# A change to a kernel

A Trainium2 kernel in raw Bass. Each change is traced through the code before it is run; then its result is given, and at the end why.

## The inputs

From the reference program:

~~~python
D_MODEL = 1024
BATCH = 1
SEQ = 256
DEPTH = 2
N_A_LAYERS = DEPTH // 2
N_B_LAYERS = DEPTH - N_A_LAYERS
D_FF = 2816
CONV_WIDTH = 3
N_HEADS = 16
N_KV_GROUPS = 4
HEADS_PER_GROUP = N_HEADS // N_KV_GROUPS
HEAD_DIM = D_MODEL // N_HEADS
N_BRANCH = 3
CMP_BLOCK = 32
CMP_STRIDE = 16
CMP_HIDDEN = 2 * HEAD_DIM
SLC_BLOCK = 64
N_SELECT = 16
WINDOW = 512
Q_BLOCK = 128
N_BUCKETS = 32
MAX_EXACT = N_BUCKETS // 2
MAX_DISTANCE = 4096
EPS = 1e-6
NEG = -1e30
BIG = 1e30
QBLK = 128
NORM_EPS = 1e-6
ROPE_BASE = 10000.0
MAX_POS_OFFSET = 4096
A_HEADS = 8
A_HEAD_DIM = 64
IDX_HEADS = 4
IDX_DIM = 64
DSA_TOPK = 256
A_WIDTH = A_HEADS * A_HEAD_DIM
B_HEADS = 4
B_QK_DIM = 64
B_V_DIM = 128
RET_CHUNK = 128
B_WIDTH = B_HEADS * B_V_DIM
C_HEADS = 4
C_QK_DIM = 64
C_V_DIM = 128
C_WIDTH = C_HEADS * C_V_DIM
D_HEADS = 8
D_NOPE_DIM = 64
D_ROPE_DIM = 32
D_V_DIM = 64
D_Q_LORA = 256
D_KV_LORA = 128
D_WIDTH = D_HEADS * D_V_DIM
EVEN_MIX_WIDTH = A_WIDTH + B_WIDTH
EVEN_IN = sum(EVEN_WIDTHS)
def setup_inputs(seed=0):
    out = dict(first_inputs(seed))
    for name, value in second_inputs(seed + 1).items():
        if name != "x":
            out[name + "_2"] = value
    return out
def setup_inputs(seed=0):
    import zlib
    import numpy as np
    out = dict(_drawn_inputs(seed))
    spreads = {}
    factors = {'ffn2_norm': 3.116,
     'attn_q_norm': 7.746,
     'kv_norm': 5.181,
     'k_norm': 7.448,
     'cmp_pe_k': 4.583,
     'post_norm_2': 3.446,
     'diff_subln_2': 6.727,
     'mla_q_norm_2': 8.0,
     'mla_kv_norm_2': 8.0}
    for name, (base, spread) in spreads.items():
        noise = np.random.default_rng([zlib.crc32(name.encode()), seed]).standard_normal(out[name].shape)
        drawn = base * np.exp(spread * noise) if base else spread * noise
        out[name] = __import__('jax').numpy.asarray(drawn.astype(out[name].dtype))
    for name, factor in factors.items():
        out[name] = (out[name] * factor).astype(out[name].dtype)
    return out
~~~

## The kernel

This version passes the check below. Parts that the changes do not touch are left out, as marked.

~~~python
from contextlib import ExitStack
import numpy as np
import concourse.bass as bass
from concourse import mybir
F32 = mybir.dt.float32
F32R = mybir.dt.float32r
BF16 = mybir.dt.bfloat16
I32 = mybir.dt.int32
ALU = mybir.AluOpType
ACT = mybir.ActivationFunctionType
AX = mybir.AxisListType.X
P = 128
T = 256
D = 1024
KT = D // P
# ... lines 16 to 24 left out
NC = 15
LAM_INIT = 0.8 - 0.6 * float(np.exp(-0.3))
SQRT_D = 0.125
# ... lines 28 to 30 left out
FIRST = 0
C_ID, C_ONE, C_BLK, C_PB, C_PD, C_M, C_DEC, C_FRB, C_FRD, C_PM = (
    0, 128, 256, 384, 512, 640, 1024, 1024 + 4 * 384, 1025 + 4 * 384, 1026 + 4 * 384)
C_W = C_PM + 1
EW = 511
BW = 383
G_FFN1_0, G_FFN1_1, G_MIX_0, G_MIX_1, G_FFN2_0, G_FFN2_1, G_PRE_0, G_PRE_1, G_POST_0, G_POST_1, G_KV = range(11)
# ... lines 38 to 74 left out
def build(nc, a, out):
    ctx = ExitStack()
    with ctx:
# ... lines 78 to 80 left out
        def S(name):
            if name not in sems:
                sems[name] = ctx.enter_context(nc.semaphore(name))
            return sems[name]
        raw_a = sb("raw_a", [P, 2, KT, T])
        raw_b = sb("raw_b", [P, 2, D])
        wah, wal = sb("wah", [P, 2, KT, T], F32R), sb("wal", [P, 2, KT, T], F32R)
# ... lines 88 to 90 left out
        cst = sb("cst", [P, C_W])
# ... lines 92 to 94 left out
        onehot = sb("onehot", [33, 2 * EW])
        rb = sb("rb", [33, 16])
        vecs = arena[:, 11].rearrange("p (a b) -> p a b", a=2)
        par = sb("par", [P, 160])
        gains = par[:, 0:88].rearrange("p (g t) -> p g t", t=KT)
# ... lines 100 to 118 left out
        hnh, hnl = sb("hnh", [P, KT, T], F32R), sb("hnl", [P, KT, T], F32R)
# ... lines 120 to 134 left out
        psum = ctx.enter_context(nc.psum_tensor("psum", [P, 8 * 512], F32))
        bank = [psum[:, 512 * i:512 * (i + 1)] for i in range(8)]
# ... lines 137 to 156 left out
        frow = t384[:, :, :, :].rearrange("p a b c -> p (a b c)")
# ... lines 158 to 178 left out
        MIX = {"nsa": [qT[:, i] for i in range(8)],
# ... lines 180 to 200 left out
            def wait_loaded(self, eng, i=0, u=0, parts=1):
                s = self.slot(u)
                eng.wait_ge(self.loaded[s], self.base[s] + 16 * parts * (1 + u // 2) + 16 * parts * i)
# ... lines 204 to 216 left out
        def staged(eng, n, first, second, middle=lambda: None):
# ... lines 218 to 248 left out
        PARAMS = []
        row = 0
        for w, n in (("ffn1_norm", 16), ("mix_norm", 16), ("ffn2_norm", 16), ("pre_norm_2", 16), ("post_norm_2", 16)):
            PARAMS.append((vecs[row:row + n, 0, :], a[w].rearrange("a (t p) -> (a t) p", p=P)))
            row += n
        PARAMS.append((vecs[80:88, 0, :], a["kv_norm"].rearrange("(t p) -> t p", p=P)))
        PARAMS.append((vecs[88:112, 0, :], a["conv_w"][0].rearrange("w (t p) -> (w t) p", p=P)))
        PARAMS.append((vecs[112:113, 0, :], a["diff_subln_2"]))
        PARAMS.append((vecs[113:115, 0, :], a["mla_q_norm_2"][0].rearrange("(t p) -> t p", p=P)))
        PARAMS.append((vecs[115:116, 0, :], a["mla_kv_norm_2"]))
        for half in range(2):
            c = slice(64 * half, 64 * half + 64)
            PARAMS.append((vecs[116:117, 0, c], a["attn_q_norm"]))
            PARAMS.append((vecs[117:120, 0, c], a["k_norm"]))
            PARAMS.append((w2k[:, c], a["cmp_w2_k"]))
# ... lines 264 to 270 stand in the diff
        block = ctx.enter_context(nc.Block())
        @block.sync
        def _(sp):
            wa, wb = Ring("a"), Ring("b")
            def load_in(f, i, u):
                wa.wait_free(sp, i, u)
                s = wa.slot(u)
                for g in range(2):
                    sp.dma_start(raw_a[:, s, :, g * P:(g + 1) * P], ffn_in[f][:, :, g, bass.ds(i * T + u * P, P)]
                                 ).then_inc(wa.loaded[s], 16)
# ... lines 281 to 283 left out
            def load_ffn(f, extra={}):
# ... lines 285 to 289 left out
                cuts = [0] + sorted(extra) + [FC // 2 - 1]
                for lo, hi in zip(cuts, cuts[1:]):
                    if lo in extra:
                        extra[lo]()
# ... lines 294 to 299 left out
                wa.advance(FC, 2)
                wb.advance(FC)
            def load_conv():
# ... lines 303 to 309 left out
                def load_groups(i, u, j, groups):
                    wa.wait_free(sp, 2 * i, 2 * u + j)
                    s = wa.slot(j)
                    for k, g in enumerate(groups):
                        sp.dma_start(raw_a[:, s, :, k * P:(k + 1) * P],
                                     conv_in[:, :, g, bass.ds(i * T + u * P, P)]).then_inc(wa.loaded[s], 16)
# ... lines 316 to 321 left out
            def load_a(dst, src):
                wa.wait_free(sp)
                s = wa.slot()
                sp.dma_start(dst(s), src).then_inc(wa.loaded[s], 16)
# ... lines 326 to 369 left out
            for j in range(4):
                half, tt = j // 2, j % 2
# ... lines 372 to 381 left out
        def fm(chunk, dst, silu_=False):
# ... lines 383 to 385 left out
        def nat(chunk, col, n, dst, func=ACT.Copy):
# ... lines 387 to 429 left out
        def nsa_duos():
            duos = []
            for pair in range(8):
# ... lines 433 to 437 left out
                duos.append(dict(kind="cmp", q=q, k=[kcT[r, g * NC:(g + 1) * NC] for r in rows],
                                 bias=tcmp[:, :].rearrange("p (i n h) -> p h i n", i=2, h=16)[:, 2 * pair:2 * pair + 2],
                                 scale=SQRT_D, v=[vc[:, g * 64:(g + 1) * 64]] * 2, rows=rows, coef=gate[0],
                                 first=True, last=False, **tile))
                for br in range(2):
                    src = [kT if (g % 2) == half else kS for half in range(2)]
# ... lines 444 to 457 left out
        def odd_duos():
# ... lines 459 to 461 left out
            for h in range(4):
                v = [cv[:, t, h * P:(h + 1) * P] for t in range(2)]
                duos.append(dict(kind="full", q=[cq[r, h] for r in rows], k=[ck[r, h] for r in rows], bias=bias,
                                 scale=SQRT_D, v=[v, v], rows=[slice(0, P)] * 2, coef="lambda", first=True, last=True,
                                 tile=h, unit=h, gate=None))
            for pair in range(4):
                hs = (2 * pair, 2 * pair + 1)
                duos.append(dict(kind="full", q=[q96[0:96, h] for h in hs], k=[k96[0:96, h] for h in hs], bias=bias,
                                 scale=96 ** -0.5, v=[[mv[:, t, h * 64:(h + 1) * 64] for t in range(2)] for h in hs],
# ... lines 471 to 486 left out
        def _(pe):
            wb = Ring("b")
            n = dict(half=0, rn=0, sq=0, sqn=0, pj=0, ffn=0, hid=0, sa=0, ps=0, res=4)
            mm = nc.tensor.matmul
            pe.sem_inc(wb.free, 2)
            def sum_squares(nacc, w, mat, src=None, dst=None):
                src = sqs[:, :] if src is None else src
                dst = bank[6] if dst is None else dst
# ... lines 495 to 503 left out
            def sum_residual():
                pe.wait_ge(S("rt_ready"), n["rn"])
                for j in range(4):
                    n["half"] += 1
                    pe.wait_ge(S("half_ready"), n["half"])
# ... lines 509 to 512 left out
            def sum_folded(tokens=False):
# ... lines 514 to 516 left out
                m = mm(bank[7][:, T:2 * T], one1, sqm[:, 0, :], start=True, stop=True)
                for tt in range(2 if tokens else 0):
                    m = mm(bank[7][:, T - 2 + tt:T - 1 + tt], sqm[:, 0, tt * P:(tt + 1) * P], one1[:, 0:1],
# ... lines 520 to 526 left out
            def mm3(dst, wh, wl, xh, xl, start, stop):
                mm(dst, wh, xh, start=start, stop=False)
                mm(dst, wh, xl, start=False, stop=False)
                return mm(dst, wl, xh, start=False, stop=stop)
            def open_bank(b):
                mm(bank[b][:, :], zero[:, 0:P], zero[:, :], start=True, stop=False)
            def close_bank(b):
                return mm(bank[b][:, :], zero[:, 0:P], zero[:, :], start=False, stop=True)
            def open_acc():
                for b in range(4):
                    mm(bank[b][:, :], zero[:, 0:P], zero[:, :], start=True, stop=False)
            def add_rows(i, u, xh, xl, chunks):
# ... lines 539 to 541 left out
                for o in range(KT):
                    c = slice(o * P, (o + 1) * P)
                    m = mm3(acc(o), wbh[:, s, c], wbl[:, s, c], xh, xl, False,
                            last and o % 2 == 1 and o < KT - 1)
                    if o == KT - 1:
                        m.then_inc(wb.free, 1)
                        if last:
                            mm(acc(o), zero[:, 0:P], zero[:, 0:T], start=False, stop=True
# ... lines 550 to 564 stand in the diff
                            for g in range(2):
                                c = slice(g * P, (g + 1) * P)
                                mm3(b[:, g * T:(g + 1) * T], wah[:, s, k, c], wal[:, s, k, c],
                                    hnh[:, k, :], hnl[:, k, :], False, False)
                        close_bank(at).then_inc(S("gu_ready"), 1)
                        return
                    for g in range(2):
                        c = slice(g * P, (g + 1) * P)
                        for k in range(KT):
                            m = mm3(b[:, g * T:(g + 1) * T], wah[:, s, k, c], wal[:, s, k, c],
                                    hnh[:, k, :], hnl[:, k, :], k == 0, k == KT - 1)
                    m.then_inc(S("gu_ready"), 1)
                def down(i, u):
                    pe.wait_ge(S("hid_ready"), n["ffn"] + u + 3 + 2 * i)
                    hs = (n["hid"] + u) % 2
                    add_rows(i, u, hidh[:, hs, :], hidl[:, hs, :], FC)
                def after_first():
                    if sums:
                        sum_folded()
                    extra()
                    pe.wait_ge(S("res_ready"), n["res"])
                    open_acc()
                    if not sums:
                        pe.wait_ge(S("gs_ready"), n["ffn"] + 3)
                staged(pe, FC, up, down, after_first)
                n["res"] += 4
                for k in ("ffn", "hid", "sa"):
                    n[k] += FC
                wb.advance(FC)
            def conv():
                n["hn"] += 4
                def gates_in(i, u):
                    pe.wait_ge(S("conv_ready"), u + 1 + 2 * i)
                    b = 4 + 2 * (u % 2)
                    if i is FIRST and u == 0:
                        s = n["sa"] % 2
                        pe.wait_ge(S("a_lo"), n["sa"] + 1)
# ... lines 602 to 610 left out
                    for g, dst in enumerate((bank[b][:, 0:T], bank[b][:, T:2 * T], bank[b + 1][:, 0:T])):
# ... lines 612 to 615 left out
                        if g != 1:
                            pe.wait_ge(S("a_lo"), n["sa"] + 2 * u + g // 2 + 1 + 4 * i)
# ... lines 618 to 628 left out
                def after_first():
                    sum_folded()
                    pe.wait_ge(S("res_ready"), n["res"])
# ... lines 632 to 637 left out
            def project(name, between=lambda chunk: None):
                jobs = JOBS[name]
                n["hn"] += 4
                for idx, job in enumerate(jobs):
                    chunk = job["chunk"]
                    pe.wait_ge(S("a_lo"), n["sa"] + chunk + 1)
# ... lines 644 to 648 left out
                    if idx == 0:
# ... lines 650 to 659 left out
                        pe.wait_ge(S("res_ready"), n["res"])
# ... lines 661 to 685 left out
            def attend(name, between=lambda st: None):
                duos = STAGES[name]
                M, d0, u0_ = len(duos), DBASE[name], UBASE[name]
                for st in range(M + LAG + 1):
# ... lines 690 to 707 left out
                    if st >= LAG and st - LAG < M:
# ... lines 709 to 716 left out
                        for i in range(1 if merged else 2):
# ... lines 718 to 722 left out
                            else:
                                pe.transpose(b[0:NC, 0:P], p[:, 0:NC], ident)
                                x = pe.transpose(b[0:NC, P:T], p[:, NC:2 * NC], ident)
                        x.then_inc(S("pt_ready"), 1)
                    if st >= LAG + 1:
# ... lines 728 to 730 left out
                        o, v_, first, last = bank[4 + gu % 2], du["v"], du["first"], du["last"]
                        pt = [ptb[:, 2 * (g % 2) + i] for i in range(2)]
                        pe.wait_ge(S("pt_copied"), g + 1)
                        if first and gu >= 2:
                            pe.wait_ge(S("o_evac"), gu - 1)
                        rows = du["rows"]
                        if du["kind"] == "cmp":
                            for i in range(2):
                                x = mm(o[rows[i], 0:T], v_[i], pt[i][0:NC, 0:T], start=first, stop=last)
                        elif du["coef"] == "lambda":
                            mm(o[:, 0:T], v_[0][0], pt[0][:, 0:T], start=True, stop=False)
                            x = mm(o[:, P:T], v_[0][1], pt[0][:, T:384], start=False, stop=True)
                        else:
                            for i in range(2):
                                mm(o[rows[i], 0:T], v_[i][0], pt[i][:, 0:T], start=first, stop=False)
                            for i in range(2):
# ... lines 747 to 782 stand in the diff
                if c in (3, 5):
                    sum_squares(1, 512, blk1)
            project("kv", kv_between)
            pe.wait_ge(S("cmp_w_loaded"), 32)
            for v in range(2):
                pe.wait_ge(S("blk_ready"), 8 * (v + 1))
                if v == 1:
                    pe.wait_ge(S("rt_ready"), n["rn"])
                for j in range(16):
                    x = mm(bank[7 - v][:, 0:60], w1s[v][:, j, :], blk[:, v, j, :], start=j == 0, stop=j == 15)
                x.then_inc(S("cmp_ready"), 1)
            ffn(sums=False)
            pe.wait_ge(S("hcmp_ready"), 2)
            def q_between(c):
                if c == 0:
                    mm(bank[0][:, 0:60], w2k[:, :], hcmp[:, 0, :], start=True, stop=True)
                    for g in range(4):
                        x = mm(bank[1][0:NC, g * 64:(g + 1) * 64], hcmp[:, 1, g * NC:(g + 1) * NC], w2v[:, :],
# ... lines 801 to 826 left out
            def retention_scores(heads):
                for h in heads:
# ... lines 829 to 834 left out
                    mm(b[:, T:384], k[:, P:T], q[:, P:T], start=True, stop=True).then_inc(S("ret_s"), 1)
# ... lines 836 to 933 left out
            for j in range(4):
                half, tt = j // 2, j % 2
# ... lines 936 to 941 left out
            for half in range(2):
                for t in range(4):
                    pe.wait_ge(S("y_part"), 4 * half + t + 1)
# ... lines 945 to 951 left out
        def _(act):
            link = Link(act, "act_link")
            n = dict(rn=0, pj=0, ffn=0, acc=0)
            wa, wb = Ring("a"), Ring("b")
            n["sa"] = 0
            act.dma_start(cst[:, 0:C_BLK], a["consts"][:, 0:C_BLK]).then_inc(S("const_loaded"), 16)
            for dst, src in PARAMS[:NGAIN]:
                act.dma_start(dst, src).then_inc(S("gains_loaded"), 16)
            def hi_a(parts=1, w=T, i=0, u=0):
                wa.wait_loaded(act, i, u, parts)
                s = (n["sa"] + u) % 2
                act.activation(wah[:, s, :, 0:w], raw_a[:, wa.slot(u), :, 0:w], ACT.Copy).then_inc(S("a_hi"), 1)
            def hi_b(i=0, u=0):
# ... lines 965 to 967 left out
                act.activation(wbh[:, s], raw_b[:, s], ACT.Copy).then_inc(S("b_hi"), 1)
            def hi_first(kind, u):
                if kind == "ffn":
                    hi_a(2, T, 0, u)
                elif kind == "conv":
                    conv_hi(0, 0, u)
                else:
                    hi_a(1, COLS[kind][u][1], 0, u)
            def first_two(kind):
                for u in range(2):
                    hi_first(kind, u)
            def conv_hi(i, u, j):
                s, parts = wa.slot(j), 2 - j
                act.wait_ge(wa.loaded[s], wa.base[s] + 16 * parts * (u + 1) + 32 * parts * i)
                act.activation(wah[:, (n["sa"] + j) % 2, :, 0:parts * P], raw_a[:, s, :, 0:parts * P], ACT.Copy
                               ).then_inc(S("a_hi"), 1)
            def squares(srcs, dst=None):
                dst = sqs[:, :] if dst is None else dst
                at = 0
# ... lines 987 to 991 left out
            def take_root(w, inv, dst=None, used=0, src=None):
                dst = rt if dst is None else dst
                src = bank[6] if src is None else src
# ... lines 995 to 1003 left out
            def root_residual(src, wait):
                act.wait_ge(S("ss_ready"), n["rn"])
                for j in range(4):
                    wait(j)
                    act.activation(sqm[:, 2 * j:2 * j + 2, :].rearrange("p t c -> p (t c)"), src(j), ACT.Square
# ... lines 1009 to 1011 left out
                act.activation(rt[:, 0:T], bank[6][:, 0:T], ACT.Sqrt, bias=eps[:, 0:1], scale=1.0 / D
                               ).then_inc(S("rt_ready"), 1)
                n["rn"] += 1
            def gained(g, j):
                for t in (2 * j, 2 * j + 1):
                    x = act.activation(hnh[:, t, :], hres[:, t, :], ACT.Copy, scale=gains[:, g, t:t + 1])
                x.then_inc(S("gh_ready"), 1)
            def square_residual(j):
                act.activation(sqm[:, 2 * j:2 * j + 2, :].rearrange("p t c -> p (t c)"),
                               hres[:, 2 * j:2 * j + 2, :].rearrange("p t c -> p (t c)"), ACT.Square
                               ).then_inc(S("sqn_ready"), 1)
            def deferred_norm(g):
                act.wait_ge(S("ss_ready"), n["rn"])
                for j in range(4):
                    act.wait_ge(S("res_ready"), 4 * n["res"] + 1 + j)
                    gained(g, j)
                    if j:
                        square_residual(j - 1)
                square_residual(3)
                load_root()
                n["res"] += 1
            def load_root():
                link(act.activation(lut[:, :], eps[:, :], ACT.Sqrt))
            def root_pairs(tokens=False):
                act.wait_ge(S("ss_ready"), n["rn"] + 1)
                act.wait_ge(S("rt_used"), n["rn"])
                lo = 0 if tokens else 2
# ... lines 1039 to 1045 stand in the diff
                    act.wait_ge(S("gs_ready"), n["ffn"] + u + 3 + 2 * i)
                    act.activation(silu[:, gs, :], tmp[:, gs, 0:T], ACT.Silu).then_inc(S("silu_ready"), 1)
                    if more_a:
                        hi_a(2, T, i, u + 2)
                    if last is not None:
                        hi_first(after, last)
                    if more_b:
                        hi_b(i, u + 1)
# ... lines 1054 to 1061 stand in the diff
                    step(c // 2, c % 2, more_a=c > 0 or not sums)
                    if c in tasks:
                        tasks[c]()
                with act.Fori(head // 2, FC // 2 - 1) as i:
                    for u in range(2):
                        step(i, u)
                n["sa"] += FC
                wa.advance(FC, 2)
                step(FC // 2 - 1, 0, False, True, 0)
                step(FC // 2 - 1, 1, False, False, 1)
                n["ffn"] += FC
                wb.advance(FC)
            def conv(after):
# ... lines 1075 to 1092 left out
                n["sa"] += 2 * KT
# ... lines 1094 to 1127 left out
            def attend(name, behind=lambda st: None):
                duos = STAGES[name]
                M, d0 = len(duos), DBASE[name]
                for st in range(M + LAG + 2):
                    if LAG <= st < M + LAG:
# ... lines 1133 to 1136 left out
                        r = slice(2 * (g % 2), 2 * (g % 2) + 2)
                        if duos[st - LAG]["coef"] == "lambda":
                            x = act.activation(ptb[:, 2 * (g % 2), :], bank[6][:, 0:384], ACT.Copy)
                        elif duos[st - LAG]["kind"] == "full":
                            x = act.activation(ptb[:, r, :], two_banks(6, P, 384), ACT.Copy)
                        else:
                            x = act.activation(ptb[0:NC, r, 0:T], two_banks(6, NC, T), ACT.Copy)
                        x.then_inc(S("pt_copied"), 1)
                    if name == "nsa" and st >= LAG + 2 and duos[st - LAG - 2]["last"]:
                        du = duos[st - LAG - 2]
                        act.wait_ge(S("pv_done"), d0 + st - LAG - 1)
                        act.activation(hnh[:, du["tile"], :], bank[4 + du["unit"] % 2][:, 0:T], ACT.Copy
                                       ).then_inc(S("o_hi"), 1)
                    if st < M:
                        g = d0 + st
                        act.wait_ge(S("max_ready"), g + 1)
                        cuts = ((0, T, 1), (T, 384, 0)) if duos[st]["kind"] == "full" else \
                            ((0, NC, 0), (NC, 2 * NC, 1))
                        for m in range(2):
                            r, p = 2 * (g % ND) + m, probs(g)[:, m]
                            for lo, hi, i in cuts:
                                x = act.activation(p[:, lo:hi], p[:, lo:hi], ACT.Exp,
                                                   scale=-1.0 if duos[st]["kind"] == "full" else 1.0,
                                                   bias=nmx[:, r, i:i + 1], accum_out=sm[:, r, i:i + 1])
                        x.then_inc(S("exp_ready"), 1)
# ... lines 1162 to 1174 stand in the diff
            def sines(i):
                act.wait_ge(S("ang_ready"), i + 1)
                act.activation(rope[:, 2 * i, :], angles[i], ACT.Sin, scale=0.5)
                act.activation(rope[:, 2 * i + 1, :], angles[i], ACT.Sin).then_inc(S("sin_ready"), 1)
# ... lines 1179 to 1185 stand in the diff
            hi_first("ffn", 1)
            ffn("kv")
            deferred_norm(G_KV)
            def pair(x, j):
                return [(x[:, 2 * j:2 * j + 2, :].rearrange("p t c -> p (t c)"), 512)]
            def kv_between(c):
                if c in (2, 4):
                    wait_scaled(act, n["pj"])
# ... lines 1194 to 1197 left out
            first_two("ffn")
            act.wait_ge(S("pj_ready"), n["pj"])
            for j in range(4):
                gained(G_FFN1_1, j)
# ... lines 1202 to 1204 left out
            ffn("q", sums=False)
            deferred_norm(G_MIX_1)
            def q_between(c):
                if c == 0:
                    act.wait_ge(S("kc_ready"), 1)
                    act.activation(vc[:, :], bank[1][0:NC, 0:T], ACT.Copy)
                    link(act.activation(kcT[:, :], bank[0][:, 0:60], ACT.Copy))
# ... lines 1212 to 1224 left out
            def even_between(c):
# ... lines 1226 to 1229 left out
                if c in (4, 6):
                    for h in (c - 4, c - 3):
# ... lines 1232 to 1234 left out
                        act.activation(relus[h % 2], bank[h % 2][:, :].rearrange("p (t c) -> p t c", t=2), ACT.Relu,
                                       scale=1.0 / 16).then_inc(S("relu_ready"), 1)
                elif c in (7, 9):
                    for h in ((0, 1) if c == 7 else (2, 3)):
                        act.wait_ge(S("ret_o"), h + 1)
                        act.activation(bqk[:, h, :], bank[6 + h % 2][:, 0:T], ACT.Copy).then_inc(S("ret_out"), 1)
# ... lines 1241 to 1255 left out
            def odd_between(c):
# ... lines 1257 to 1267 left out
                elif c == 5:
                    for j in range(4):
                        act.wait_ge(S("q96_mm"), j + 1)
                        act.activation(q96[0:96, 2 * j:2 * j + 2, :].rearrange("p t c -> p (t c)"),
                                       bank[j][0:96, :], ACT.Copy).then_inc(S("q96_evac"), 1)
                elif c == 6:
                    act.wait_ge(S("mv_mm"), 1)
                    for tt in range(2):
                        act.activation(mv[:, tt, :], bank[6 + tt][:, :], ACT.Copy).then_inc(S("mv_evac"), 1)
                elif c == 7:
                    for j in range(4):
                        act.wait_ge(S("k96_mm"), j + 1)
                        act.activation(k96[0:64, 2 * j:2 * j + 2, :].rearrange("p t c -> p (t c)"),
                                       bank[j][0:64, :], ACT.Copy).then_inc(S("k96_evac"), 1)
# ... lines 1282 to 1293 left out
            for j in (0, 1, 3):
                half, tt = j // 2, j % 2
# ... lines 1296 to 1299 left out
        def _(v):
            link = Link(v, "dve_link")
            n = dict(rn=0, ffn=0, hid=0, acc=0, sa=0, ra=0, gh=0, sqn=0, pj=0)
            v.sem_inc(S("a_free"), 2)
            v.sem_inc(S("hid_ready"), 2)
            v.sem_inc(S("gs_ready"), 2)
            v.sem_inc(S("conv_ready"), 2)
            def inverse_root(w):
                v.wait_ge(S("rt_ready"), n["rn"] + 1)
                link(v.reciprocal(rstd[:, 0:w], rt[:, 0:w]))
                v.sem_inc(S("rt_used"), 1)
                n["rn"] += 1
            def inverse_rms(tokens=False):
# ... lines 1313 to 1315 left out
                v.sem_inc(S("rt_used"), 1)
                if tokens:
                    v.sem_inc(S("rms_ready"), 1)
                n["rn"] += 1
            def lo_a(w=T, i=0, u=0):
                v.wait_ge(S("a_hi"), n["sa"] + u + 1 + 2 * i)
                s = (n["sa"] + u) % 2
                v.tensor_tensor(wal[:, s, :, 0:w], raw_a[:, (n["ra"] + u) % 2, :, 0:w],
                                wah[:, s, :, 0:w].bitcast(F32), ALU.subtract).then_inc(S("a_lo"), 1)
                v.wait_ge(S("a_lo"), n["sa"] + u + 1 + 2 * i)
                v.sem_inc(S("a_free"), 1)
            def lo_first(kind, u):
                lo_a(T if kind == "ffn" else (T, P)[u] if kind == "conv" else COLS[kind][u][1], 0, u)
            def first_two(kind):
                for u in range(2):
                    lo_first(kind, u)
            def gained_lo(g, j):
                n["gh"] += 1
                v.wait_ge(S("gh_ready"), n["gh"])
                for t in (2 * j, 2 * j + 1):
                    x = v.scalar_tensor_tensor(hnl[:, t, :], hres[:, t, :], gains[:, g, t:t + 1],
                                               hnh[:, t, :].bitcast(F32), ALU.mult, ALU.subtract)
                x.then_inc(S("hn_ready"), 1)
# ... lines 1339 to 1376 left out
            def residual(scale, g=None):
                for b in range(4):
# ... lines 1379 to 1381 left out
                    v.scalar_tensor_tensor(h, bank[b][:, :], scale, h, ALU.mult, ALU.add
                                           ).then_inc(S("res_ready"), 1)
# ... lines 1384 to 1388 left out
            def post_residual(g, following=None, last=False):
# ... lines 1390 to 1402 left out
                for j in range(4):
# ... lines 1404 to 1409 left out
                    v.tensor_tensor(h, h, tmp[:, j % 2, :], ALU.add).then_inc(S("res_ready"), 1)
# ... lines 1411 to 1415 left out
            def ffn(after, sums=True, tasks={}):
                if sums:
                    inverse_rms()
                def step(i, u, more=True):
                    hs, gs = (n["hid"] + u) % 2, (n["ffn"] + u) % 2
                    v.wait_ge(S("gu_ready"), n["ffn"] + u + 1 + 2 * i)
                    v.tensor_tensor(tmp[:, gs, :].rearrange("p (g c) -> p g c", g=2),
                                    bank[4 + gs][:, :].rearrange("p (g c) -> p g c", g=2),
                                    rln[:, None, :].to_broadcast([P, 2, T]), ALU.mult).then_inc(S("gs_ready"), 1)
                    v.wait_ge(S("silu_ready"), n["ffn"] + u + 1 + 2 * i)
                    link(v.tensor_tensor(hf[:, hs, :], silu[:, gs, :], tmp[:, gs, T:2 * T], ALU.mult))
                    v.wait_ge(wb_free, WB["n"] + u + 1 + 2 * i)
                    split(hidh[:, hs, :], hidl[:, hs, :], hf[:, hs, :]).then_inc(S("hid_ready"), 1)
                    if more:
                        lo_a(T, i, u + 2)
                head = max(tasks, default=-1) // 2 * 2 + 2
                for c in range(head):
                    step(c // 2, c % 2)
                    if c in tasks:
                        tasks[c]()
                base = link.n - 2 * head
                with v.Fori(head // 2, FC // 2 - 1) as i:
                    for u in range(2):
                        link.n = i * 4 + (base + 2 * u)
                        step(i, u)
                link.n = base + 2 * (FC - 2)
                advance_a(FC)
                step(FC // 2 - 1, 0, False)
                lo_first(after, 0)
                step(FC // 2 - 1, 1, False)
                n["ffn"] += FC
                n["hid"] += FC
                WB["n"] += FC
            wb_free = S("b_free")
            WB = dict(n=0)
            def conv(after):
# ... lines 1452 to 1476 left out
                def lo_conv(i, u, j):
                    at = n["sa"] + 2 * u + j + 1 + 4 * i
                    s, w = (n["sa"] + j) % 2, (2 - j) * P
                    v.wait_ge(S("a_hi"), at)
                    v.tensor_tensor(wal[:, s, :, 0:w], raw_a[:, (n["ra"] + j) % 2, :, 0:w],
                                    wah[:, s, :, 0:w].bitcast(F32), ALU.subtract).then_inc(S("a_lo"), 1)
                    v.wait_ge(S("a_lo"), at)
                    v.sem_inc(S("a_free"), 1)
# ... lines 1485 to 1501 left out
            def attend(name, between=lambda st: None, behind=lambda st: None):
# ... lines 1503 to 1505 left out
                for st in range(M + back):
# ... lines 1507 to 1527 left out
                            link(v.scalar_tensor_tensor(p, s_, du["scale"], du["bias"], ALU.mult, ALU.add))
# ... lines 1529 to 1560 left out
                    if st >= back and duos[st - back]["last"]:
                        g, du = d0 + st - back, duos[st - back]
                        tile = du["tile"]
                        dst = MIX[name][tile]
                        v.wait_ge(S("pv_done"), g + 1)
                        src = bank[4 + (u0_ + du["unit"]) % 2][:, 0:T]
                        if name == "nsa":
                            v.wait_ge(S("o_hi"), du["unit"] + 1)
                            x = v.tensor_tensor(hnl[:, tile, :], src, hnh[:, tile, :].bitcast(F32), ALU.subtract)
                        elif du["gate"] is None:
                            x = v.tensor_copy(dst, src)
                        else:
                            if name == "odd":
                                wait_finished(v, PJ["odd"])
                            x = v.tensor_tensor(dst, src, du["gate"], ALU.mult)
                        x.then_inc(S("o_evac"), 1)
                        if name == "nsa":
                            v.wait_ge(S("o_evac"), u0_ + du["unit"] + 1)
                            v.sem_inc(S("tile_ready"), 1)
                        elif name != "odd" or tile >= 4:
                            v.wait_ge(S("o_evac"), u0_ + du["unit"] + 1)
                            split(hnh[:, tile, :], hnl[:, tile, :], dst).then_inc(S("tile_ready"), 1)
                        elif tile % 2:
                            v.wait_ge(S("o_evac"), u0_ + du["unit"] + 1)
                            v.sem_inc(S("c_out"), 1)
                    behind(st)
            def mix_rest(name):
                v.wait_ge(S("b_lo"), WB["n"] + 2 + POOL_LOWS[name])
                for c in range(POOL_LOWS[name], KT):
                    v.wait_ge(S("b_hi"), WB["n"] + c + 1)
                    v.tensor_tensor(wbl[:, c % 2], raw_b[:, c % 2], wbh[:, c % 2].bitcast(F32), ALU.subtract
                                    ).then_inc(S("b_lo"), 1)
                WB["n"] += KT
# ... lines 1594 to 1616 stand in the diff
                link(v.tensor_copy(ang, posi[:, :]))
                link(v.tensor_scalar(ang, ang, cst[:, col:col + 1], None, ALU.mult))
                link(v.tensor_scalar(turn[:, :], ang, 1.0 / (2 * np.pi), MAGIC, ALU.mult, ALU.add))
                link(v.tensor_scalar(turn[:, :], turn[:, :], -MAGIC, None, ALU.add))
                for part in (PI_A, PI_B, PI_C):
                    link(v.scalar_tensor_tensor(ang, turn[:, :], -part, ang, ALU.mult, ALU.add))
                link(v.tensor_scalar(ang, ang, float(np.float32(3.14159)), float(np.float32(-3.14159)),
                                     ALU.min, ALU.max))
                v.sem_inc(S("ang_ready"), 1)
# ... lines 1626 to 1633 left out
            ffn("conv", tasks={1: copy_parameters, 3: first_angle, 4: lambda: reduce_angle(angles[1], C_FRD),
                               6: lambda: cosines(0), 7: lambda: cosines(1)})
            residual(0.5, G_MIX_0)
            lo_first("conv", 1)
            conv("ffn")
            residual(1.0, G_FFN2_0)
            lo_first("ffn", 1)
            ffn("kv")
            residual(0.5, G_KV)
            lo_first("kv", 1)
# ... lines 1644 to 1650 left out
            v.sem_inc(S("kT_ready"), 1)
# ... lines 1652 to 1669 left out
            def late_queries(st):
                if st in (6, 9, 12, 15):
# ... lines 1672 to 1678 left out
                    v.sem_inc(S("late_queries"), 1)
                    if t == 1:
                        v.sem_inc(S("rt_used"), 1)
# ... lines 1682 to 1684 left out
            v.sem_inc(S("nsa_in"), 1)
# ... lines 1686 to 1698 left out
            def index_sums(heads):
                for h in heads:
# ... lines 1701 to 1708 left out
                    v.sem_inc(S("score_done"), 1)
# ... lines 1710 to 1715 left out
            def group_norm(j):
                v.wait_ge(S("rt_ready"), n["rn"] + 1)
                link(v.reciprocal(rstd[:, 0:512], (rt, sqs)[j][:, 0:512]))
                v.sem_inc(S("rt_used"), 1)
# ... lines 1720 to 1738 left out
            def even_between(c):
# ... lines 1740 to 1744 left out
                elif c == 3:
                    rotate(2)
                    rotate(3)
                    v.sem_inc(S("rot_ready"), 1)
# ... lines 1749 to 1761 left out
                elif c == 10:
                    v.wait_ge(S("gn_sum"), 1)
                    for j in range(2):
                        r2 = bqk[:, 2 * j:2 * j + 2, :].rearrange("p t c -> p (t c)")
                        link(v.scalar_tensor_tensor(r2, bank[2 + j][:, :], -1.0 / P, r2, ALU.mult, ALU.add))
                        v.sem_inc(S("gn_centered"), 1)
# ... lines 1768 to 1773 left out
            v.sem_inc(S("dsa_in"), 1)
# ... lines 1775 to 1793 left out
            def odd_between(c):
                if c == 0:
# ... lines 1796 to 1799 left out
                    v.sem_inc(S("lam_in"), 1)
# ... lines 1801 to 1810 left out
                elif c == 4:
                    v.wait_ge(S("dkr_swap"), 1)
                    link(v.tensor_tensor(tmp[r, 0, 0:T], bank[7][r, 0:T], rope[r, 3, :], ALU.mult))
                    v.sem_inc(S("dkr_turned"), 1)
# ... lines 1815 to 1831 left out
            v.sem_inc(S("odd_in"), 1)
            def c_norm(j):
                v.wait_ge(S("rt_ready"), n["rn"] + (1, 2)[j == 0])
                link(v.reciprocal(rstd[:, 0:512], (rt, sqs)[j][:, 0:512]))
                v.sem_inc(S("rt_used"), 1)
# ... lines 1837 to 1841 left out
                t2 = slice(2 * j, 2 * j + 2)
                split(hnh[:, t2, :].rearrange("p t c -> p (t c)"), hnl[:, t2, :].rearrange("p t c -> p (t c)"),
# ... lines 1844 to 1852 left out
        def _(g):
            g.sem_inc(S("b_lo"), 2)
            n = dict(b=0, sa=0)
            def after_first_a(name):
                g.wait_ge(S("a_lo"), n["sa"] + 2)
                n["sa"] += {"ffn": FC, "conv": 2 * KT}[name]
            def lo_b(i=0, u=0):
                g.wait_ge(S("b_hi"), n["b"] + u + 1 + 2 * i)
                s = (n["b"] + u) % 2
                g.tensor_tensor(wbl[:, s], raw_b[:, s], wbh[:, s].bitcast(F32), ALU.subtract
                                ).then_inc(S("b_lo"), 1)
            def rows(chunks_):
                chunks(g, chunks_, lo_b)
                n["b"] += chunks_
# ... lines 1867 to 1872 stand in the diff
            for c in range(FC):
                lo_b(c // 2, c % 2)
                if c == 1:
                    g.wait_ge(S("bias_copied"), 1)
                if c % 2 and c < 16:
                    q = slice(8 * (c - 1), 8 * (c + 1))
                    g.dma_start(fscr[q].rearrange("q h m -> h q m"),
                                frow[0:16, None, 0:BW].to_broadcast([16, 16, BW])).then_inc(S("bias_stored"), 16)
            n["b"] += FC
            after_first_a("conv")
# ... lines 1883 to 1885 left out
            n["sa"] += len(KV_COLS)
# ... lines 1887 to 1890 left out
            g.wait_ge(S("par_ready"), 2)
            for w in range(2):
                for gr in range(4):
                    for b in range(2):
                        src = raw if gr % 2 == b else raws
                        r = slice(64 * b, 64 * b + 64)
                        t = src[r, 2 * w + gr // 2]
                        t = bass.AP(t.tensor, t.offset + b, [t.ap[0], [2, 16], [16, NC]])
                        e = pe_kv[r, w, :]
                        e = bass.AP(e.tensor, e.offset, [e.ap[0], [1, 16], [0, NC]])
                        g.tensor_tensor(blk[r, w, :, gr * NC:(gr + 1) * NC], t, e, ALU.add
# ... lines 1902 to 1934 left out
def kernel(**inputs):
# ... lines 1936 to 1938 left out
    consts, onehot = shape_constants()
# ... lines 1940 to 1948 left out
~~~

## The check

Each version is built for the chip and then run in the instruction-level simulator with its race detector on. The run must end, and the outputs must be finite and agree with the reference within bounds. A version can fail by a data race, a semaphore race, a deadlock, NaN or inf, wrong values, a read of memory that it has not written, or a refusal by the build. The simulator fills memory that was never written with NaN and refuses most reads of bytes that still belong to an earlier tile.

## Change 1, to the kernel above

~~~diff
--- before.py
+++ after.py
@@ -264,7 +264,7 @@
         for i, w in enumerate(("cmp_pe_k", "cmp_pe_v")):
             PARAMS.append((vecs[16 * i:16 * i + 16, 1, :], a[w].rearrange("(j b) d -> j (b d)", b=2)))
         PARAMS.append((w2v[:, :], a["cmp_w2_v"]))
-        NPAR, NGAIN = len(PARAMS), 6
+        NPAR, NGAIN = len(PARAMS), 1
         OUT_ORDER = {"nsa": list(range(8)), "even": list(range(8)), "odd": [4, 5, 6, 7, 0, 1, 2, 3]}
         Y_BANK = (4, 5, 7, 6)
         POOL_LOWS = {"nsa": 2, "even": 7, "odd": 6}
@@ -550,15 +550,18 @@
                                ).then_inc(S("acc_ready"), 1)
                     elif last and o % 2:
                         m.then_inc(S("acc_ready"), 1)
-            def ffn(sums=True, extra=lambda: None):
+            def ffn(sums=True, extra=lambda: None, halves=False):
                 n["hn"] += 4
                 def up(i, u):
-                    pe.wait_ge(S("a_lo"), n["sa"] + u + 1 + 2 * i)
+                    if not (halves and i is FIRST and u == 0):
+                        pe.wait_ge(S("a_lo"), n["sa"] + u + 1 + 2 * i)
                     pe.wait_ge(S("gs_ready"), n["ffn"] + u + 1 + 2 * i)
                     s, at = (n["sa"] + u) % 2, 4 + (n["ffn"] + u) % 2
                     b = bank[at]
                     if i is FIRST and u == 0:
                         for k in range(KT):
+                            if halves and k % 4 == 0:
+                                pe.wait_ge(S("first_lo"), k // 4 + 1)
                             wait_hn(k)
                             if k == 0:
                                 open_bank(at)
@@ -747,36 +750,34 @@
                                 x = mm(o[rows[i], P:T], v_[i][1], pt[i][:, T:384], start=False, stop=last)
                         x.then_inc(S("pv_done"), 1)
             pe.wait_ge(S("const_loaded"), 16)
-            pe.wait_ge(S("gains_loaded"), 16 * NGAIN)
-            pe.transpose(bank[6][:, 0:88], vecs[0:88, 0, :], cst[0:88, C_ID:C_ID + 88]).then_inc(S("par_turned"), 1)
-            pe.wait_ge(S("onehot_loaded"), 32)
-            pe.wait_ge(S("rb_one"), 1)
-            mm(bank[7][0:16, 0:EW], rb[:, :], onehot[:, 0:EW], start=True, stop=True).then_inc(S("rows_ready"), 1)
+            pe.wait_ge(S("gains_loaded"), 16)
+            pe.transpose(bank[6][:, 0:16], vecs[0:16, 0, :], cst[0:16, C_ID:C_ID + 16]).then_inc(S("par_turned"), 1)
             pe.wait_ge(S("x_loaded"), 32)
-            pe.wait_ge(S("zero_ready"), 1)
             for j in range(4):
                 for t in range(2):
                     for tt in range(2):
                         x = pe.transpose(bank[j][:, t * T + tt * P:t * T + (tt + 1) * P],
                                          xn[:, tt, (2 * j + t) * P:(2 * j + t + 1) * P], ident)
                 x.then_inc(S("xt_ready"), 1)
-            pe.wait_ge(S("bias_copied"), 1)
-            mm(bank[7][0:16, 0:EW], rb[:, :], onehot[:, EW:2 * EW], start=True, stop=True).then_inc(S("rows_ready"), 1)
+            pe.wait_ge(S("onehot_loaded"), 32)
+            pe.wait_ge(S("rb_one"), 1)
+            mm(bank[7][0:16, 0:EW], rb[:, :], onehot[:, 0:EW], start=True, stop=True).then_inc(S("rows_ready"), 1)
             pe.wait_ge(S("par_ready"), 1)
-            pe.wait_ge(S("turned_rows_copied"), 1)
             for i in range(2):
                 for b in range(NC):
                     at = EW + 224 + P * i - 16 * b
-                    x = pe.transpose(bank[6][:, (i * NC + b) * 16:(i * NC + b + 1) * 16], frow[0:16, at:at + P],
-                                     cst[0:16, C_ID:C_ID + 16])
+                    x = mm(bank[6][:, (i * NC + b) * 16:(i * NC + b + 1) * 16], onehot[:, at:at + P], rb[:, :],
+                           start=True, stop=True)
             x.then_inc(S("bias_ready"), 1)
+            pe.wait_ge(S("zero_ready"), 1)
+            pe.wait_ge(S("bias_copied"), 1)
             def rest_of_parameters():
                 pe.wait_ge(S("params_loaded"), 16 * (NPAR - NGAIN))
                 pe.wait_ge(S("tcmp_copied"), 1)
                 pe.transpose(bank[6][:, 0:120], vecs[0:120, 0, :], cst[0:120, C_ID:C_ID + 120])
                 pe.transpose(bank[6][:, 128:160], vecs[0:32, 1, :], cst[0:32, C_ID:C_ID + 32]
                              ).then_inc(S("par_turned"), 1)
-            ffn(extra=rest_of_parameters)
+            ffn(extra=rest_of_parameters, halves=True)
             conv()
             ffn()
             def kv_between(c):
@@ -1039,7 +1040,7 @@
                 act.activation(rt[:, lo:T + 2], bank[7][:, T - 2 + lo:2 * T], ACT.Sqrt, bias=eps[:, 0:1], scale=1.0 / D
                                ).then_inc(S("rt_ready"), 1)
                 n["rn"] += 1
-            def ffn(after, sums=True, tasks={}, first=lambda: None):
+            def ffn(after, sums=True, tasks={}, first=lambda: None, root_first=False):
                 hi_b()
                 def step(i, u, more_a=True, more_b=True, last=None):
                     gs = (n["ffn"] + u) % 2
@@ -1054,8 +1055,11 @@
                 first()
                 if sums:
                     act.wait_ge(S("gu_ready"), n["ffn"] + 1)
-                    hi_a(2, T, 0, 2)
+                    if not root_first:
+                        hi_a(2, T, 0, 2)
                     root_pairs()
+                    if root_first:
+                        hi_a(2, T, 0, 2)
                     link(act.activation(lut[:, :], eps[:, :], ACT.Silu))
                 head = 2 + max(tasks, default=0) // 2 * 2
                 for c in range(head):
@@ -1162,13 +1166,30 @@
                     behind(st)
             act.wait_ge(S("eps_ready"), 1)
             load_root()
+            act.wait_ge(S("par_ready"), 1)
+            for j in range(4):
+                act.wait_ge(S("xt_ready"), j + 1)
+                for t in range(2):
+                    x = act.activation(hnh[:, 2 * j + t, :], bank[j][:, t * T:(t + 1) * T], ACT.Copy,
+                                       scale=gains[:, G_FFN1_0, 2 * j + t:2 * j + t + 1])
+                x.then_inc(S("gh_ready"), 1)
+            wa.wait_loaded(act, 0, 0, 2)
+            for half in range(2):
+                k = slice(4 * half, 4 * half + 4)
+                x = act.activation(wah[:, 0, k, :], raw_a[:, 0, k, :], ACT.Copy)
+                x.then_inc(S("first_hi"), 1)
             act.wait_ge(S("rows_ready"), 1)
             act.activation(frow[0:16, 0:EW], bank[7][0:16, 0:EW], ACT.Copy, scale=1.0 / SQRT_D
                            ).then_inc(S("bias_copied"), 1)
-            act.wait_ge(S("par_ready"), 1)
-            deferred_norm(G_FFN1_0)
-            first_two("ffn")
-            for dst, src in PARAMS[NGAIN:]:
+            for j in range(4):
+                act.wait_ge(S("res_ready"), j + 1)
+                square_residual(j)
+            load_root()
+            n["res"] += 1
+            act.wait_ge(S("first_hi"), 2)
+            act.sem_inc(S("a_hi"), 1)
+            hi_first("ffn", 1)
+            for dst, src in PARAMS[6:]:
                 act.dma_start(dst, src).then_inc(S("params_loaded"), 16)
             act.dma_start(cst[:, C_BLK:C_W], a["consts"][:, C_BLK:C_W]).then_inc(S("rest_loaded"), 16)
             act.dma_start(posi[:, :], a["positions_2"].to_broadcast([P, T])).then_inc(S("rest_loaded"), 16)
@@ -1179,7 +1200,7 @@
             def copy_compressed_biases():
                 act.wait_ge(S("bias_ready"), 1)
                 act.activation(tcmp[:, 0:480], bank[6][:, 0:480], ACT.Copy).then_inc(S("tcmp_copied"), 1)
-            ffn("conv", tasks={4: lambda: sines(0), 5: lambda: sines(1)}, first=copy_compressed_biases)
+            ffn("conv", tasks={4: lambda: sines(0), 5: lambda: sines(1)}, first=copy_compressed_biases, root_first=True)
             deferred_norm(G_MIX_0)
             conv("ffn")
             deferred_norm(G_FFN2_0)
@@ -1594,23 +1615,28 @@
             v.memset(eps[:, :], EPS).then_inc(S("eps_ready"), 1)
             v.memset(zero[:, :], 0.0).then_inc(S("zero_ready"), 1)
             v.wait_ge(S("par_turned"), 1)
-            v.tensor_copy(par[:, 0:88], bank[6][:, 0:88]).then_inc(S("par_ready"), 1)
+            v.tensor_copy(par[:, 0:16], bank[6][:, 0:16]).then_inc(S("par_ready"), 1)
             for j in range(4):
                 v.wait_ge(S("xt_ready"), j + 1)
                 v.tensor_copy(hres[:, 2 * j:2 * j + 2, :].rearrange("p t c -> p (t c)"), bank[j][:, :]
                               ).then_inc(S("res_ready"), 1)
             v.wait_ge(S("par_ready"), 1)
-            for j in range(4):
-                gained_lo(G_FFN1_0, j)
-                if j == 1:
-                    v.wait_ge(S("rows_ready"), 2)
-                    v.tensor_copy(frow[0:16, EW:2 * EW], bank[7][0:16, 0:EW]).then_inc(S("turned_rows_copied"), 1)
-            lo_first("ffn", 0)
+            for half in range(2):
+                for j in (2 * half, 2 * half + 1):
+                    v.wait_ge(S("res_ready"), j + 1)
+                    gained_lo(G_FFN1_0, j)
+                k = slice(4 * half, 4 * half + 4)
+                v.wait_ge(S("first_hi"), half + 1)
+                v.tensor_tensor(wal[:, 0, k, :], raw_a[:, 0, k, :], wah[:, 0, k, :].bitcast(F32), ALU.subtract
+                                ).then_inc(S("first_lo"), 1)
+            v.wait_ge(S("first_lo"), 2)
+            v.sem_inc(S("a_lo"), 1)
+            v.sem_inc(S("a_free"), 1)
             fold_squares()
             lo_first("ffn", 1)
             def copy_parameters():
                 v.wait_ge(S("par_turned"), 2)
-                v.tensor_copy(par[:, 88:120], bank[6][:, 88:120])
+                v.tensor_copy(par[:, 16:120], bank[6][:, 16:120])
                 link(v.tensor_copy(par[:, 128:160], bank[6][:, 128:160]))
                 v.sem_inc(S("par_ready"), 1)
             def reduce_angle(ang, col):
@@ -1867,6 +1893,8 @@
             g.memset(rb[32:33, :], 1.0).then_inc(S("rb_one"), 1)
             g.dma_start(onehot[:, :], a["onehot"]).then_inc(S("onehot_loaded"), 16)
             g.dma_start(rb[0:32, :], a["rel_bias"]).then_inc(S("onehot_loaded"), 16)
+            for dst, src in PARAMS[NGAIN:6]:
+                g.dma_start(dst, src).then_inc(S("params_loaded"), 16)
             g.wait_ge(S("rb_one"), 1)
             g.dma_start(lamp[:, :, :], a["diff_lambda_2"].to_broadcast([P, 4, 64])).then_inc(S("lamp_loaded"), 16)
             after_first_a("ffn")
~~~

### Trace

1. The diff, hunk by hunk.
 - NGAIN goes 6→1.
 - PE `ffn` gains `halves`: `up(FIRST,0)` skips `a_lo` and waits `first_lo` at k=0 and k=4.
 - PE prologue: a 16-row transpose into bank 6; the `rows_ready` matmul into bank 7 after the x transposes; the turned-row matmul and frow transposes become 30 direct matmuls `onehot`×`rb` into bank 6; `zero_ready` and `bias_copied` waits move to the end.
 - ACT `ffn` gains `root_first`: `root_pairs` before `hi_a(2,T,0,2)`.
 - ACT prologue: hnh comes from banks 0-3, wah slot 0 in two halves (`first_hi`), then frow, squares, `a_hi`.
 - ACT passes `root_first=True`.
 - DVE: par[0:16] first, wal slot 0 in halves (`first_lo`), later par[16:120].
 - Pool: issues PARAMS[1:6] on `params_loaded`.

2. Parameter counts. PARAMS[0] is `ffn1_norm`, 16 rows, so `gains_loaded` reaches 16, and PE waits 16 before reading vecs[0:16]. Pool issues entries 1..5 (5 DMAs), ACT issues 6..NPAR-1. The sum is NPAR-1, and PE waits `16 * (NPAR - NGAIN)` = 16(NPAR-1). Two queues feed one semaphore, but the wait asks for the full total, so no subset of completions can meet it. Every vecs row is thus landed before the 120-row transpose.

3. Are gains 16:88 read before they exist? G_FFN1_0 uses par[0:8], written by `par[:, 0:16]`. G_MIX_0 uses par[16:24], now written in `copy_parameters` at DVE task 1. ACT reads it in `deferred_norm(G_MIX_0)` after `res_ready` ≥ 5, which DVE raises in `residual(0.5, G_MIX_0)`, after its whole ffn. The 16:120 copy precedes a linked copy on the same engine, and `link` waits for that one; the Trainium skill's ScalarE/VectorE FIFO statement covers the queue. G_FFN1_1 is par[8:16] and is kept by the later copy. Closed.

4. The new bias product. Old: frow = rb.T@onehot, then transposed, giving [128,16]. New: `onehot[:, at:at+P]`.T@rb, also [128,16], contraction 33 rows from partition 0. The old second row copy had no scale, so values agree. at for i=0,b=14 is 511+224-224=511; for i=1,b=0 it is 863, ending 991 < 1022. Columns run to 480 in bank 6. Each matmul starts and stops, so clearing bits harms nothing. `rb_one` and `onehot_loaded` 32 were awaited just before. Bank 6 was read by DVE for par; `par_ready` 1 orders that. Sound.

5. Bank 7. Rows go to 0:511; ACT reads them and raises `bias_copied`; PE waits it before `ffn`, whose `sum_folded` writes bank 7. Pool reads frow[0:BW] after `bias_copied` 1. The turned half of frow has no printed reader left. The `zero_ready` wait still precedes `open_bank`.

6. Weight halves. ACT waits `wait_loaded(act,0,0,2)` = base+32 on slot 0, writes wah[:,0,0:4] then 4:8, `first_hi` 1 and 2. DVE waits `first_hi` half+1, subtracts, `first_lo` 1 and 2. PE waits 1 at k=0 and 2 at k=4; DVE's wait on ACT carries wah to PE. Then ACT waits `first_hi` 2, raises `a_hi` to 1, and `hi_first("ffn",1)` raises it to 2. DVE waits `first_lo` 2, raises `a_lo` to 1 and `a_free`, then `lo_first` needs `a_hi` ≥ 0+1+1=2. Pool's `after_first_a` still asks 2. A sequencer increment could run ahead of engine work, but both follow a completion wait. SP refills raw_a slot 0 only after `a_free`, when both readers are done. Middle trip u=2: `hi_a` writes wah slot 0 after `gu_ready` 1, so PE is finished with it; the later counts are unchanged.

7. Does a cycle arise? ACT: par_ready, xt_ready 1..4, load, first_hi, rows_ready, bias_copied, res_ready 1..4, squares. DVE: par_turned, xt_ready, res_ready, gh_ready, first_hi, first_lo, fold. PE: gains, x, rows, par_ready, bias, bias_copied, ffn. PE's `bias_copied` depends on ACT, which needs PE's already issued work, DVE's `par_ready` and the SP load. No loop.

8. `root_first`: ACT waits `ss_ready` before making unit 2. Can PE's `sum_folded` need unit 2? A third `up` asks `gs_ready` 3, which DVE raises only with the root's result, so the sum must already precede it. Unit 1 is ready. The body of `staged` is left out, but that dependency existed before. `extra()` needs `tcmp_copied`, issued by `first()` ahead of the root, and `params_loaded`, whose ACT DMAs are issued before `ffn`. No hang.

9. hnh from PSUM. ACT reads bank j after `xt_ready` j+1 and scales by gains; hres is a copy of the same fp32, so hnh is unchanged. `gained_lo` waits `gh_ready` 1..4 and hres's own `res_ready`. PE reopens banks 0-3 in `open_acc`; its `res_ready` covers DVE only. ACT's reads reach PE through gh_ready → DVE → hn_ready → `wait_hn(k)` inside the first `up`, earlier in PE order. The write-after-read is ordered.

10. Same banks, two readers. ACT's `activation(hnh..., bank[j]...)` and DVE's `tensor_copy(hres..., bank[j])` both follow `xt_ready` j+1 with nothing between them. The Trainium skill's PSUM page says reads against reads by two engines in one bank × quadrant collide on silicon. The bytes have no writer at that time, so it is no data race in the ordinary sense; whether the check's detector counts two reads as a bank conflict is not shown. This remains open and is the one real exposure.

11. Squares: ACT waits `res_ready` j+1, reads hres, writes sqm; `sqn_ready` counts 4 as before and `fold_squares` follows. `n["res"]` rises once and `load_root` is called the same number of times, so `link` counts agree.

12. Weighing: counts, values and waits close. The riskiest new access is ACT's read of banks 0-3 beside DVE's; against PE's later writes it is closed by `wait_hn(k)`, and against DVE's read only by both being reads. The forecast is a pass, with a bank conflict as the main alternative.

Verdict before the run: it passes the check (chance of passing: 73 in 100).

### Result

The version failed with a data race.

~~~text
PsumBankConflict: PSUM bank conflict (core 0): Activation READ(psum) and the earlier DVE READ(psum) both use PSUM bank 0, partitions 0-31, and nothing orders them: the earlier instruction is DVE instruction #4 and engine Activation is only synchronized with DVE instructions through #3.
Prior Instruction I-7392 : DVE TensorCopy wait:S[xt_ready]>=1 out=[dt.float32@hres_set:[[2048, 128], [1, 512]]] in=[dt.float32@psum_set:[[4096, 128], [1, 512]]]  update:S[res_ready]++1
Current Instruction I-6068 : ACT Activation wait:S[xt_ready]>=1 out=[dt.float32r@hnh_set:[[2048, 128], [1, 256]]] in=[dt.float32@psum_set:[[4096, 128], [1, 256]], 0, dt.float32@par_set:[[160, 128], [1, 1]], 0] func=ActivationFunctionType.Copy 
~~~

## Trying a fix

Step 10 found it: DVE's `tensor_copy` to `hres` (DVE #4) and ACT's `hnh` activation both read bank 0 after `xt_ready` 1, while ACT is synchronized only through DVE #3. ACT must wait for `res_ready` `j + 1`, which also covers banks 1 to 3.

~~~diff
--- before.py
+++ after.py
@@ -1169,5 +1169,5 @@
             act.wait_ge(S("par_ready"), 1)
             for j in range(4):
-                act.wait_ge(S("xt_ready"), j + 1)
+                act.wait_ge(S("res_ready"), j + 1)
                 for t in range(2):
                     x = act.activation(hnh[:, 2 * j + t, :], bank[j][:, t * T:(t + 1) * T], ACT.Copy,
~~~

Each `res_ready` count comes from DVE's finished copy of bank `j`, itself behind `xt_ready`, so ACT follows both the transposes and the DVE read. DVE reaches these copies needing nothing from ACT, so no cycle arises, and no count changes. The remaining risk is a fault hidden later, in the half-slot handshakes, the parameter DMAs from two queues or a left-out use of `NGAIN`; the printed waits there close. Chance of passing: 85 in 100.

The patched version stopped with an error in the simulator.

~~~text
RuntimeError: Attempt to update semaphore #136 params_loaded but it's being used by a software dma
~~~

### A second try, on top of the first

The bank conflict is not reported again: the first cause held, and a second fault that it hid likely now shows. In ACT's program order the `PARAMS[6:]` DMAs stand behind the four `hnh` reads, where the first run stopped. The message names semaphore #136, `params_loaded`, but no instruction. Pool issues `PARAMS[NGAIN:6]` on it, 5 software DMAs, and ACT issues `PARAMS[6:]`, hardware-generated ones, on the same semaphore. The Pool lines that the change added set this off; step 2 weighed only the total. A repair needs one semaphore per kind of DMA, both awaited before PE's 120-row transpose: 16 * (6 - NGAIN) = 80 for Pool and 16 * (NPAR - 6) for ACT. This leaves the five loads on Pool. The other printed load semaphores show no such mixture.

~~~diff
--- before.py
+++ after.py
@@ -773,5 +773,6 @@
             pe.wait_ge(S("bias_copied"), 1)
             def rest_of_parameters():
-                pe.wait_ge(S("params_loaded"), 16 * (NPAR - NGAIN))
+                pe.wait_ge(S("norms_loaded"), 16 * (6 - NGAIN))
+                pe.wait_ge(S("params_loaded"), 16 * (NPAR - 6))
                 pe.wait_ge(S("tcmp_copied"), 1)
                 pe.transpose(bank[6][:, 0:120], vecs[0:120, 0, :], cst[0:120, C_ID:C_ID + 120])
@@ -1895,5 +1896,5 @@
             g.dma_start(rb[0:32, :], a["rel_bias"]).then_inc(S("onehot_loaded"), 16)
             for dst, src in PARAMS[NGAIN:6]:
-                g.dma_start(dst, src).then_inc(S("params_loaded"), 16)
+                g.dma_start(dst, src).then_inc(S("norms_loaded"), 16)
             g.wait_ge(S("rb_one"), 1)
             g.dma_start(lamp[:, :, :], a["diff_lambda_2"].to_broadcast([P, 4, 64])).then_inc(S("lamp_loaded"), 16)
~~~

Each semaphore now has increments from one kind of DMA, and the two totals cover the same NPAR - 1 loads before the transposes. `norms_loaded` adds one semaphore. The risks are a left-out wait that expects the old total on `params_loaded`, which would hang, and a race later in the kernel that both stops hid. The printed handshakes behind this point close, so a pass is likely. Chance of passing: 84 in 100.

The patched version passed the check.

The pass confirms that both reported faults are gone; the chip was not tried. The patch cures both. It gives up the overlap of ACT's and DVE's reads of one bank, and keeps the halves and Pool's five DMAs. ACT's later `res_ready` waits before `square_residual(j)` are now redundant. "the four `hnh` reads" is wrong: four banks give eight activations. The first try's "needing nothing from ACT" is wrong too: DVE first waits for `par_turned`, whose transpose needs the `const_loaded` and `gains_loaded` DMAs that ACT issues. ACT issues them before its new wait, so there is still no cycle. The second try guessed that left-out lines await no old total.

## Why change 1 failed

Two engines on one PSUM bank and quadrant must be ordered, reads included. The rule comes from the message and the Trainium skill's PSUM page. Before the change, `deferred_norm` waited for `res_ready`, and `gained` read `hres` in SBUF, so ACT never touched banks 0-3 there.

The second rule comes from the second run's message: a semaphore in use by a software DMA refuses another kind of update. Before the change, ACT alone issued the printed `params_loaded` DMAs. The pass after the split bears this out.

On a chip the two reads could overlap, since both start on one semaphore. The PSUM page measures ScalarE-read with VectorE-read on one bank and quadrant as `PSUM_COLLISION`, status 1004, with mostly wrong data for the readers. This kernel was not run on a chip, and no run shows what the shared semaphore would do there.

The trace in hindsight. Step 10 found the exact pair: `activation(hnh..., bank[j]...)` and `tensor_copy(hres..., bank[j])`, "with nothing between them". It cited the page's rule that reads against reads collide. It then set the pair aside as "no data race in the ordinary sense" and left open whether the detector counts it.

The check's text does not name bank conflicts, but the page's rule makes no exception for these reads, and the detector reported the pair. Step 12 repeated the error by calling the pair closed "only by both being reads". That is no ordering, and the forecast of a pass rested on it. Step 9 showed only that PE's later writes are ordered and that the values agree, which does not help this pair.

Step 2 saw that "Two queues feed one semaphore" and judged only whether the full total could be met early. Its arithmetic holds, since 5 and NPAR - 6 loads make NPAR - 1. It did not ask whether a software DMA and a hardware-generated one may update the same semaphore.

To carry over. When a change moves an engine's source from an SBUF copy to the PSUM bank being copied, check that a wait orders it against every other engine on that bank and quadrant, reads against reads included. Two waits on the same producer's semaphore order neither reader against the other. When a change moves some DMAs of a group to Pool, give them a semaphore of their own and split the awaited total; a correct sum on a shared semaphore is not enough.
